# A change to a kernel

A Trainium2 kernel in Tile. Each change is traced through the code before it is run; then its result is given, and at the end why.

## The inputs

From the reference program:

~~~python
D_MODEL = 2048
BATCH = 1
SEQ = 256
DEPTH = 1
D_RNN = 2048
N_RNN_BLOCKS = 8
RNN_BLOCK = D_RNN // N_RNN_BLOCKS
CONV_WIDTH = 4
LRU_C = 8.0
N_Q_HEADS = 32
N_KV_HEADS = 4
HEAD_DIM = 64
Q_GROUP = N_Q_HEADS // N_KV_HEADS
WINDOW = 128
ATTN_BLOCK = 128
ROPE_THETA = 10000.0
D_FF = 4 * D_MODEL
RMS_EPS = 1e-6
NEG_INF = -1e30
IN_SPLITS = (D_RNN, D_RNN, N_Q_HEADS * HEAD_DIM, N_KV_HEADS * HEAD_DIM, N_KV_HEADS * HEAD_DIM, D_MODEL, D_MODEL)
IN_OFFSETS = tuple(int(o) for o in np.cumsum(IN_SPLITS)[:-1])
D_IN = int(sum(IN_SPLITS))
kernel_name = "hybrid_rglru_swa_sink_gated_block"
_drawn_inputs = setup_inputs
def setup_inputs(seed: int = 0) -> dict:
    key = jax.random.key(seed)
    ks = jax.random.split(key, 20)
    f32 = jnp.float32
    L = DEPTH
    def nrm(k, shape, scale):
        return jax.random.normal(k, shape, f32) * scale
    def gain(k):
        return 1.0 + 0.05 * jax.random.normal(k, (L, D_MODEL), f32)
    x = jax.random.normal(ks[0], (BATCH, SEQ, D_MODEL), f32)
    positions = jnp.broadcast_to(jnp.arange(SEQ, dtype=jnp.int32)[None, :], (BATCH, SEQ))
    u = jax.random.uniform(ks[9], (L, D_RNN), f32, 0.9, 0.999)
    a0 = u ** (1.0 / LRU_C)
    lru_lambda = jnp.log(a0) - jnp.log1p(-a0)
    return {
        "x": x,
        "positions": positions,
        "norm_mix_pre": gain(ks[1]),
        "w_in": nrm(ks[2], (L, D_MODEL, D_IN), D_MODEL ** -0.5),
        "conv_w": nrm(ks[3], (L, CONV_WIDTH, D_RNN), CONV_WIDTH ** -0.5),
        "conv_b": nrm(ks[4], (L, D_RNN), 0.01),
        "w_rg_a": nrm(ks[5], (L, N_RNN_BLOCKS, RNN_BLOCK, RNN_BLOCK), RNN_BLOCK ** -0.5),
        "b_rg_a": nrm(ks[6], (L, D_RNN), 0.01),
        "w_rg_x": nrm(ks[7], (L, N_RNN_BLOCKS, RNN_BLOCK, RNN_BLOCK), RNN_BLOCK ** -0.5),
        "b_rg_x": nrm(ks[8], (L, D_RNN), 0.01),
        "lru_lambda": lru_lambda,
        "attn_sinks": nrm(ks[10], (L, N_Q_HEADS), 0.5),
        "w_rnn_proj": nrm(ks[11], (L, D_RNN, D_MODEL), D_RNN ** -0.5),
        "w_attn_proj": nrm(ks[12], (L, N_Q_HEADS * HEAD_DIM, D_MODEL), (N_Q_HEADS * HEAD_DIM) ** -0.5),
        "w_out": nrm(ks[13], (L, D_MODEL, D_MODEL), D_MODEL ** -0.5),
        "norm_mix_post": gain(ks[14]),
        "norm_mlp_pre": gain(ks[15]),
        "w_mlp_up": nrm(ks[16], (L, D_MODEL, D_FF), D_MODEL ** -0.5),
        "w_mlp_down": nrm(ks[17], (L, D_FF, D_MODEL), D_FF ** -0.5),
        "norm_mlp_post": gain(ks[18]),
    }
def setup_inputs(seed=0):
    import zlib
    import numpy as np
    out = dict(_drawn_inputs(seed))
    spreads = {}
    factors = {'b_rg_a': 40.888, 'b_rg_x': 23.429, 'attn_sinks': 3.938}
    for name, (base, spread) in spreads.items():
        noise = np.random.default_rng([zlib.crc32(name.encode()), seed]).standard_normal(out[name].shape)
        drawn = base * np.exp(spread * noise) if base else spread * noise
        out[name] = __import__('jax').numpy.asarray(drawn.astype(out[name].dtype))
    for name, factor in factors.items():
        out[name] = (out[name] * factor).astype(out[name].dtype)
    return out
~~~

## The kernel

This version passes the check below. Parts that the changes do not touch are left out, as marked.

~~~python
from contextlib import ExitStack
import numpy as np
import concourse.bass as bass
import concourse.tile as tile
from concourse import mybir
from concourse.masks import make_identity
F32 = mybir.dt.float32
F32R = mybir.dt.float32r
I32 = mybir.dt.int32
AF = mybir.ActivationFunctionType
ALU = mybir.AluOpType
AX = mybir.AxisListType
P = 128
D = 2048
S = 256
TB = 2
KT = 16
NH, NKV, HD = 32, 4, 64
DFF = 8192
EPS = 1e-6
# ... lines 21 to 27 stand in the diff
    for _ in range(7):
        c = float(np.floor(rest / lsb) * lsb)
        parts.append(c)
# ... lines 31 to 36 stand in the diff
        self.raw, self.parts = {}, {}
# ... lines 38 to 49 stand in the diff
        while self.split < min(n, 2 * len(self.chunks)):
            j = self.split
            if j // 2 in self.sums:
                self.split_sums(j)
                self.split += 2
                continue
            self.load_to(j + 1)
            self.parts[j] = self.two_parts(self.raw.pop(j), j)
            self.split += 1
    def two_parts(self, src, j):
        hi = self.pool.tile([P, 1024], F32R, tag="whi", bufs=WHALF, name=f"whi{j}")
        lo = self.pool.tile([P, 1024], F32R, tag="wlo", bufs=WHALF, name=f"wlo{j}")
        self.pin(self.nc.scalar.copy(hi, src))
        self.pin(self.nc.vector.tensor_tensor(lo, src, hi.bitcast(F32), ALU.subtract))
        return hi, lo
    def split_high(self):
        j = self.split
        self.load_to(j + 1)
        hi = self.pool.tile([P, 1024], F32R, tag="whi", bufs=WHALF, name=f"whi{j}")
        self.pin(self.nc.scalar.copy(hi, self.raw[j]))
        self.split += 1
        self.high.append((j, hi))
        return hi
    def split_low(self):
        j, hi = self.high.pop(0)
        lo = self.pool.tile([P, 1024], F32R, tag="wlo", bufs=WHALF, name=f"wlo{j}")
        self.pin(self.nc.vector.tensor_tensor(lo, self.raw.pop(j), hi.bitcast(F32), ALU.subtract))
        self.parts[j] = hi, lo
    def split_sums(self, j):
# ... lines 79 to 105 stand in the diff
            self.ahead(j)
        else:
# ... lines 108 to 113 stand in the diff
        return self.parts.pop(j)
PRIO = 300
WARM = 10
AHEAD = 6
HELD_LAST = 5
R2_AT = 2
FIRST = 8
def layer(tc, x, few, kx_first, kx_rest, pos_row, gains, w_q, w_xy, w_rg, w_g, w_rp, w_ap, w_out,
          w_up, w_dn, out):
    nc = tc.nc
    ctx = ExitStack()
    enter = ctx.enter_context
    const = enter(tc.tile_pool(name="const", bufs=1))
    big = enter(tc.tile_pool(name="big", bufs=12))
    wpool = enter(tc.tile_pool(name="w", bufs=2))
    psa = enter(tc.tile_pool(name="psa", bufs=2, space=bass.MemoryType.PSUM))
    pairs = [psa, psa]
    mm = nc.tensor.matmul
    chunks = [None] * (FIRST // 2)
    for g in range(NKV):
        chunks += [w_g[16 + 4 * g + i] for i in range(4)]
        chunks += [w_q[4 * g + i] for i in range(4)]
    def xy_chunks(m):
        return [w_xy[4 * m + i] for i in range(4)] + [w_xy[16 + 4 * m + i] for i in range(4)]
    for m in range(4):
        chunks += xy_chunks(m)
        if m < 2:
            chunks += [w_ap[8 * m + i] for i in range(8)]
        if m < 3:
            chunks += [w_rg[m]]
    def four(w, n):
        return [w[4 * n + i] for i in range(4)]
    chunks += four(w_g, 0) + [w_rg[3]] + four(w_g, 1)
    for n in range(4):
        chunks += four(w_rp, n)
# ... lines 149 to 159 stand in the diff
    def flat(t):
        return t.rearrange("p a b c -> p (a b c)")
    ws = Stream(nc, wpool, chunks, lambda name: flat(unit(name, F32)), sums)
    def units(name):
        return [unit(f"{name}{i}") for i in range(4)]
    def bank(pool, name):
        return pool.tile([P, 512], F32, tag=pool.name, name=name)
    waiting = []
    def pump(n=1):
        for _ in range(n):
            while waiting:
                try:
                    next(waiting[0])
                    break
                except StopIteration:
                    waiting.pop(0)
    def pair(name):
        pool = pairs[0]
        pairs.append(pairs.pop(0))
        return pool.tile([P, 2, 2, S], F32, tag="pair" + pool.name, name=name)
    def a_pair(acts, out, prio=0):
        ps = pair("ps")
        def run(j, part, ks=range(8)):
            f, half = j // 2, j % 2
            for k in ks:
                kt = half * 8 + k
                a, w = acts[kt // 4][:, kt % 4], parts[j][part][:, k * P : k * P + P]
                if part:
# ... lines 188 to 191 left out
        at = ws.at
        parts = [ws.half()]
        run(0, 0)
        parts.append(ws.half(False))
        run(1, 0)
        pump()
        parts.append(ws.half(False))
        run(2, 0, (0,))
        run(0, 1)
        ws.ahead(at + 1)
        pump()
        run(1, 1)
        ws.ahead(at + 2)
        run(2, 1)
        parts.append(ws.half(False))
# ... lines 207 to 209 left out
        ws.ahead(at + 3)
        run(3, 0)
        pump()
        with tc.high_priority(prio) if prio else ExitStack():
            nc.scalar.copy(out, ps[:, :, 1, :])
            nc.vector.tensor_tensor(out, ps[:, :, 0, :], out, ALU.add)
    def b_step(banks, acts, kt, hi, lo, last, tbs=(0, 1)):
        a = acts[kt // 4][:, kt % 4]
        first = kt == 0
        nb = len(banks[tbs[0]])
        for tb in tbs:
            t = slice(tb * P, tb * P + P)
            for n in range(nb):
                mm(banks[tb][n], a[:, 0, t], hi[:, n * 512 : n * 512 + 512], start=first, stop=False)
            for n in range(nb):
                mm(banks[tb][n], a[:, 0, t], lo[:, n * 512 : n * 512 + 512], start=False, stop=False)
            for n in range(nb):
                mm(banks[tb][n], a[:, 1, t], hi[:, n * 512 : n * 512 + 512], start=False, stop=last)
    def b_pass512(acts, banks, every=2):
        for j in range(8):
            hi, lo = ws.half()
            for i in range(2):
                c = slice(i * 512, i * 512 + 512)
                b_step([[b] for b in banks], acts, 2 * j + i, hi[:, c], lo[:, c], 2 * j + i == KT - 1)
            if (j + 1) % every == 0:
                pump()
        return banks
    def two_banks(name):
# ... lines 238 to 243 stand in the diff
    psb = ctx_ps.enter_context(tc.tile_pool(name="psb", bufs=2, space=bass.MemoryType.PSUM))
    psm = ctx_ps.enter_context(tc.tile_pool(name="psm", bufs=2, space=bass.MemoryType.PSUM))
    def t2(name, dt=F32):
        return pa.tile([P, 512], dt, tag="t2", bufs=T2, name=name)
    x_v = x.rearrange("(t p) d -> t p d", p=P)
    def quarter(q):
        return slice(q * 512, q * 512 + 512)
    tiny = const.tile([P, 194], F32, name="tiny")
    ifr, sink = [tiny[:, a : a + 32] for a in (0, 32)]
    vec = tiny[:, 64:192].rearrange("p (a b) -> p a b", a=8)
    pos_i = tiny[:, 192:194].bitcast(I32)
    kx, at = [], 0
    for k in range(KT):
        if k % 2 == 0:
            place, at = flat(unit(f"kx{k}", F32)), 0
        n = 512 + S + (KT if k == 0 else 0)
        kx.append(place[:, at : at + n])
        at += n
        (nc.scalar if k in (1, 3) else nc.sync).dma_start(kx[k], kx_rest[k - 1] if k else kx_first)
        if k == 5:
            nc.sync.dma_start(tiny, few)
    gcol = kx[0][:, 512 + S :]
    ws.load_to(FIRST + WRAW)
    x_nat = [[t2("xq") for q in range(4)] for tb in range(TB)]
    for tb in range(TB):
# ... lines 269 to 276 left out
    sq3 = const.tile([P, TB, 5], F32, name="sq3")
# ... lines 278 to 290 left out
    hT = units("hT")
    pin = ws.pin = tc.keep_in_program_order
    def part(k):
        q, i, g, src = k // 4, k % 4, gcol[:, k : k + 1], kx[k][:, 512 : 512 + S]
        pin(nc.scalar.activation(hT[q][:, i, 0, :], src, AF.Copy, scale=g))
        pin(nc.vector.scalar_tensor_tensor(hT[q][:, i, 1, :], src, g, hT[q][:, i, 0, :].bitcast(F32), ALU.mult,
                                           ALU.subtract))
    kv = [bank(psb, f"kv{tb}") for tb in range(TB)]
    def kv_step(kt, hi, lo):
        c, src = quarter(kt % 2), kx[kt][:, 0:512]
        if kt:
            pin(nc.scalar.copy(hi[:, c], src))
        else:
            pin(nc.vector.tensor_copy(hi[:, c], src))
        part(kt)
        pin(nc.vector.tensor_tensor(lo[:, c], src, hi[:, c].bitcast(F32), ALU.subtract))
        for x, w in ((0, hi), (1, hi), (0, lo)):
            for tb in range(TB):
                pin(mm(kv[tb], hT[kt // 4][:, kt % 4, x, tb * P : tb * P + P], w[:, c],
                       start=kt == 0 and w is hi and x == 0, stop=kt == KT - 1 and w is lo))
    def squares(tb):
        for q in range(4):
            x, into = x_nat[tb][q], sq[:, 0, tb, q : q + 1]
            nc.scalar.activation(x, x, AF.Square, accum_out=into)
# ... lines 315 to 323 left out
    def angles():
        pin(nc.vector.tensor_copy(posf, pos_i))
        for tb in range(TB):
            pin(nc.vector.tensor_scalar(ang[:, tb, :], ifr, posf[:, tb : tb + 1], None, ALU.mult))
        pin(nc.vector.tensor_scalar(turns, ang, 1.0 / TWO_PI, None, ALU.mult))
        yield
        pin(nc.vector.tensor_scalar(turns, turns, 12582912.0, 12582912.0, ALU.add, ALU.subtract))
        for i, part in enumerate(two_pi_parts()):
            if i % 3 == 2:
                yield
            pin(nc.vector.scalar_tensor_tensor(ang, turns, -part, ang, ALU.mult, ALU.add))
# ... lines 335 to 343 left out
    for kt in range(KT):
        if kt % 2 == 0:
            halves = [wpool.tile([P, 1024], F32R, tag=tag, bufs=WHALF, name=f"{tag}{kt // 2}") for tag in ("whi", "wlo")]
        kv_step(kt, *halves)
        if kt > 8 and kt % 2:
            next(angle, None)
    sines()
    ws.pin = lambda i: i
    ws.ahead(ws.at - 1)
    r0, r0h = [], []
    rT = pa.tile([P, S], F32, name="rT")
    def first_norm():
        spread = t2("spread")
        for tb in range(TB):
# ... lines 358 to 360 left out
            r0.append(r)
            r0h.append(half)
# ... lines 363 to 366 left out
    def spread_r0(spread):
        pr = bank(psm, "pr")
        for tb in range(TB):
            t = slice(tb * P, tb * P + P)
            mm(pr[:, t], ones, spread[:, t], start=True, stop=True)
        nc.scalar.copy(rT, pr[:, 0:S])
    mask1 = pa.tile([P, S], F32, name="mask1")
    nc.gpsimd.memset(mask1, 0.0)
    nc.gpsimd.affine_select(out=mask1, in_=mask1, compare_op=ALU.is_gt, fill=NEG, base=0, pattern=[[1, S]],
                            channel_multiplier=-1)
    nc.gpsimd.affine_select(out=mask1, in_=mask1, compare_op=ALU.is_ge, fill=NEG, base=P, pattern=[[-1, S]],
                            channel_multiplier=1)
    mask0 = mask1[:, P:S]
    def rope(ps, tb, heads, dsts):
# ... lines 381 to 385 left out
        c3 = cc[:, tb].rearrange("p a b -> p (a b)").unsqueeze(1).to_broadcast([P, heads, HD])
        s3 = ss[:, tb].rearrange("p a b -> p (a b)").unsqueeze(1).to_broadcast([P, heads, HD])
# ... lines 388 to 393 left out
    kT = pa.tile([P, NKV, S], F32, name="kT")
    def keys_values(banks):
        yield
        squares(0)
        yield
        squares(1)
        yield
        spread = first_norm()
        turned = []
        for tb in range(TB):
# ... lines 404 to 407 left out
            turned.append(k2)
            yield
        yield
        for tb, k2 in enumerate(turned):
# ... lines 412 to 414 left out
            nc.scalar.copy(kT[:, :, tb * P : tb * P + P], ps.rearrange("p (g t) -> p g t", g=NKV))
            yield
        spread_r0(spread)
    yatt = []
    def attention(g, banks):
        qT = pa.tile([P, 4, S], F32, tag="qT", bufs=2, name=f"qT{g}")
        for tb in range(TB):
            qr = t2("qr")
            rope(banks[tb], tb, 8, [qr.rearrange("p (h d) -> p h d", h=8)])
            yield
# ... lines 425 to 427 left out
            nc.scalar.copy(qT[:, :, tb * P : tb * P + P], ps.rearrange("p (g t) -> p g t", g=4))
        yatt.append(unit(f"yatt{g}"))
        yield
        sk = sink[:, 8 * g : 8 * g + 8]
        rooms, stats, tiles = {}, {}, {}
        def scores(tb, j, both):
            w = P * (1 + tb)
            per = 512 // w
            if j == 0:
                rooms[tb] = flat(unit("s", F32)).rearrange("p (n c) -> p n c", c=512)
                stats[tb] = pa.tile([P, 4, 8], F32, tag="stat", bufs=3, name="stat")
# ... lines 439 to 446 left out
        def masked(tb, j, both):
            w = P * (1 + tb)
            per = 512 // w
            for par in range(2):
                at = par * 4 + j * per
                s3 = rooms[tb][:, at // per, :].rearrange("p (h k) -> p h k", h=per)
                mk = (mask1 if tb else mask0).unsqueeze(1).to_broadcast([P, per, w])
                nc.vector.scalar_tensor_tensor(s3, both[par].rearrange("p (h k) -> p h k", h=per), HD ** -0.5, mk,
                                               ALU.mult, ALU.add)
                nc.vector.tensor_reduce(stats[tb][:, 0, at : at + per], s3, AX.X, ALU.max)
                tiles[tb].append((s3, at))
# ... lines 458 to 463 left out
        def exponents(tb, which):
            stat = stats[tb]
            per = 512 // (P * (1 + tb))
            for k in which:
                s3, at = tiles[tb][k]
                for i in range(per):
                    c = slice(at + i, at + i + 1)
                    nc.scalar.activation(s3[:, i, :], s3[:, i, :], AF.Exp, bias=stat[:, 1, c],
                                         accum_out=stat[:, 3, c])
        def shares(tb):
# ... lines 474 to 478 left out
            for s3, at in tiles[tb]:
                nc.vector.tensor_tensor(s3, s3, stat[:, 2, at : at + per].unsqueeze(2).to_broadcast([P, per, w]),
                                        ALU.mult)
        pT = {}
        def turn_probs(tb, pars=(0, 1)):
            nk = 1 + tb
            per = 4 // nk
            if tb and 0 in pars:
                rooms["pT"] = flat(unit("pT", F32)).rearrange("p (n c) -> p n c", c=512)
            room_p = rooms["pT"] if tb else rooms[tb][:, 2:4, :]
            for par in pars:
                for kb in range(nk):
                    ps = bank(psb if last_group and tb and par else psm, "pt")
                    for h in range(4):
                        s3, at = tiles[tb][h // per * 2 + par]
                        nc.tensor.transpose(ps[:, h * P : h * P + P], s3[:, h % per, kb * P : kb * P + P], ident)
                    t = room_p[:, par * nk + kb, :]
                    nc.scalar.copy(t, ps)
                    pT[tb, par, kb] = t
        last_group = g == NKV - 1
        one = scores(0, 0, [bank(psm, "sc") for par in range(2)])
        two = scores(1, 0, [bank(psb, "sc") for par in range(2)])
        if not last_group:
            three = scores(1, 1, two_banks("sc"))
        masked(*one)
        maxima(0)
        exponents(0, (0, 1))
        yield
        masked(*two)
        yield
        if last_group:
            yield
# ... lines 511 to 514 left out
        yield
        shares(0)
        exponents(1, (1,))
        yield
        exponents(1, (2, 3))
        yield
        turn_probs(0)
        shares(1)
        yield
        yield
        turn_probs(1, (0,))
        if not last_group:
            yield
        turn_probs(1, (1,))
        yield
        if last_group:
            yield
        for tb in range(TB):
# ... lines 533 to 539 left out
            nc.scalar.copy(hi, p3)
            nc.vector.tensor_tensor(yatt[g][:, :, 1, tb * P : tb * P + P], p3, hi.bitcast(F32), ALU.subtract)
    waiting.append(keys_values(kv))
# ... lines 543 to 545 left out
    for g in range(NKV):
        m1.append(pa.tile([P, TB, 512], F32, tag="m1", bufs=4, name=f"m1{g}"))
        for tb, b in enumerate(b_pass512(hT, two_banks("g"), 1)):
            nc.scalar.activation(m1[g][:, tb], b, AF.Tanh, scale=r0h[tb])
        waiting.append(attention(g, b_pass512(hT, [bank(psb, f"q{tb}") for tb in range(TB)], 1)))
# ... lines 551 to 573 left out
    rst_i = t2("rst_i", I32)[:, 0:S]
    nc.sync.dma_start(rst_i, pos_row.partition_broadcast(P))
    rst = small("rst", [P, S])
    keep = small("keep", [P, S])
# ... lines 578 to 584 left out
    def conv(n, xc):
        p3 = wide(t2("px"))
        a_pair(hT, p3)
        nc.vector.tensor_tensor(p3, p3, rT.unsqueeze(1).to_broadcast([P, 2, S]), ALU.mult)
        x3 = wide(xc)
        for f in range(2):
# ... lines 591 to 593 left out
            for back in (1, 2, 3):
                nc.vector.scalar_tensor_tensor(x3[:, f, back:], p3[:, f, : S - back],
                                               vec[:, 3 - back, c : c + 1], x3[:, f, back:], ALU.mult, ALU.add)
        xs = pa.tile([P, 2, 2, S], F32R, tag="xs", bufs=2, name="xs")
        nc.scalar.copy(xs[:, :, 0, :], x3)
        nc.vector.tensor_tensor(xs[:, :, 1, :], x3, xs[:, :, 0, :].bitcast(F32), ALU.subtract)
        rnn[n] = [xc, xs]
    def gelu(n, th):
        py = t2("py")
        a_pair(hT, wide(py))
        nc.vector.tensor_tensor(wide(py), wide(py), rT.unsqueeze(1).to_broadcast([P, 2, S]), ALU.mult)
        u = t2("u")
        nc.scalar.activation(u, py, AF.Square)
# ... lines 607 to 609 left out
        rnn[n].append(th)
    def gates(m):
        hold = []
        for n in (2 * m, 2 * m + 1):
            hi, lo = ws.half()
            xc, xs, th = rnn.pop(n)
            room = flat(unit("room", F32))
            ga, gx, a, s = [room[:, i * 512 : i * 512 + 512] for i in range(4)]
            for gate, g in enumerate((ga, gx)):
                pg = bank(psg, "pg")
                for f in range(2):
                    for k in range(2):
                        c0 = (gate * 2 + k) * 256 + f * P
                        c = slice(c0, c0 + P)
# ... lines 624 to 626 left out
                        mm(dst, lo[:, c], xs[:, k, 0, :], start=False, stop=k == 1)
# ... lines 628 to 637 left out
            bc = [P, 2, S]
            nc.vector.tensor_tensor(wide(a), wide(a), keep.unsqueeze(1).to_broadcast(bc), ALU.mult)
            nc.vector.tensor_tensor(wide(s), wide(s), rst.unsqueeze(1).to_broadcast(bc), ALU.max)
            nc.scalar.activation(ga, a, AF.Square)
            nc.vector.scalar_tensor_tensor(s, ga, 1.0, s, ALU.add, ALU.mult)
            nc.vector.scalar_tensor_tensor(gx, gx, 1.0, xc, ALU.add, ALU.mult)
            hold.append((n, a, gx, s, th, ga))
        for n, a, gx, s, th, h in hold:
            nc.scalar.activation(s, s, AF.Sqrt, scale=0.25)
        y = unit(f"yrnn{m}")
        yrnn.append(y)
        for n, a, gx, s, th, h in hold:
            nc.vector.tensor_tensor(gx, gx, s, ALU.mult)
            for f in range(2):
                c = slice(f * S, f * S + S)
# ... lines 653 to 656 left out
            nc.scalar.copy(hi, wide(th))
            nc.vector.tensor_tensor(y[:, e : e + 2, 1, :], wide(th), hi.bitcast(F32), ALU.subtract)
    def recur(m):
        room = flat(unit("xct", F32)).rearrange("p (n c) -> p n c", c=512)
        for i in range(2):
            conv(2 * m + i, room[:, i, :])
        for i in range(2):
            gelu(2 * m + i, room[:, 2 + i, :])
    def attn_proj(n):
        for tb, b in enumerate(b_pass512(yatt, two_banks("pp"))):
            m = m1[n][:, tb]
            nc.vector.scalar_tensor_tensor(m, m, 1.0, b, ALU.add, ALU.mult)
    for m in range(4):
        recur(m)
        if m == 0:
            pump(99)
            ctx_ps.close()
            psg = ctx1.enter_context(tc.tile_pool(name="psg", bufs=2, space=bass.MemoryType.PSUM))
            pairs.append(ctx1.enter_context(tc.tile_pool(name="psa2", bufs=1, space=bass.MemoryType.PSUM)))
        if m < 2:
            for i in range(2):
                attn_proj(2 * m + i)
        if m < 3:
            gates(m)
    def g_rnn():
        gs = []
        for b in b_pass512(hT, two_banks("g")):
# ... lines 684 to 691 stand in the diff
                nc.tensor.transpose(ps[:, i * P : i * P + P], g[:, i * P : i * P + P], ident)
            p3 = ps.rearrange("p (a b) -> p a b", a=4)
            t = slice(tb * P, tb * P + P)
            hi = mixT[n][:, :, 0, t]
            nc.scalar.activation(hi, p3, AF.Copy, scale=0.5)
            nc.vector.scalar_tensor_tensor(mixT[n][:, :, 1, t], p3, 0.5, hi.bitcast(F32), ALU.mult, ALU.subtract)
# ... lines 698 to 703 stand in the diff
        while n == 3 and pairs[0] is psa:
            pairs.append(pairs.pop(0))
        for tb, b in enumerate(b_pass512(yrnn, two_banks("pp"))):
            nc.vector.scalar_tensor_tensor(gs[tb], gs[tb], 1.0, b, ALU.add, ALU.mult)
            nc.vector.tensor_tensor(gs[tb], gs[tb], m1[n][:, tb], ALU.add)
        waiting.append(merge(n, gs))
        if n < 2:
            ahead.append(g_rnn())
    pump(99)
    ctx1.close()
    pairs[:] = [psa]
# ... lines 715 to 721 stand in the diff
    x1 = po.tile([P, TB, D], F32, name="x1")
    og = po.tile([P, TB, D], F32, name="og")
    x1_away = away.tile([TB, P, D], F32, name="x1_away")
    acc_away = away.tile([TB, P, D], F32, name="acc_away")
    for tb in range(TB):
        nc.sync.dma_start(x1[:, tb, :], x_v[tb])
    gp = po.tile([P, D], F32, name="gp")
    nc.sync.dma_start(gp, gains[1].partition_broadcast(P))
    g2 = flat(unit("g2", F32))
    nc.sync.dma_start(g2, gains[2].partition_broadcast(P))
    def u2(name):
        return pb.tile([P, 512], F32, tag="u2", bufs=4, name=name)
    def o_pass(acts, banks, n_held):
        for kt in range(KT - n_held):
            hi, lo = ws.half()
            b_step(banks, acts, kt, hi, lo, False)
        return [(kt,) + ws.half(False) for kt in range(KT - n_held, KT)]
    gpg2 = flat(unit("gpg2", F32))
    for q in range(4):
        nc.vector.tensor_tensor(gpg2[:, quarter(q)], gp[:, quarter(q)], g2[:, quarter(q)], ALU.mult)
    xg = [flat(unit(f"xg{tb}", F32)) for tb in range(TB)]
    h2 = [flat(unit(f"h2{tb}", F32)) for tb in range(TB)]
    for tb in range(TB):
# ... lines 745 to 748 left out
    h2T = units("h2T")
    def square(tb, q, b):
        pin(nc.scalar.activation(u2("j"), b, AF.Square, accum_out=sq[:, 1, tb, q : q + 1]))
# ... lines 752 to 754 left out
    held = o_pass(mixT, banks, HELD)
    for tb in range(TB):
        for i in range(2):
            for kt, hi, lo in held:
                b_step({tb: [banks[tb][i]]}, mixT, kt, hi[:, quarter(i)], lo[:, quarter(i)], kt == KT - 1, (tb,))
# ... lines 760 to 765 left out
    ws.ahead(ws.at - 1)
    for tb in range(TB):
# ... lines 768 to 770 left out
    held = o_pass(mixT, banks, HELD)
    ws.split_to(ws.at + 2)
    ws.pin = pin
    def last_step(tb, i, kt, hi, lo):
        a, c = mixT[kt // 4][:, kt % 4], quarter(i)
        for x, w in ((0, hi), (0, lo), (1, hi)):
# ... lines 777 to 780 left out
    def norm(tb, between=lambda: None):
        a, b = [st[:, 4 + 2 * tb + i : 5 + 2 * tb + i] for i in range(2)]
        pin(nc.vector.tensor_reduce(a, sq[:, 1, tb, :], AX.X, ALU.add))
        pin(nc.scalar.activation(b, a, AF.Sqrt, bias=eps, scale=1.0 / D))
        between()
        pin(nc.vector.reciprocal(a, b))
        r1.append(a)
        for q in range(4 - tb):
            scaled(tb, q)
    def turned(tb, q):
        for i in range(4):
            k = 4 * q + i
            pin(nc.tensor.transpose(rooms[tb][q][:, i * P : i * P + P], h2[tb][:, k * P : k * P + P], ident))
    def high(tb, q):
        t = slice(tb * P, tb * P + P)
        p3 = rooms[tb][q].rearrange("p (a b) -> p a b", a=4)
        order["high"] = pin(nc.scalar.copy(h2T[q][:, :, 0, t], p3)).ins
    def low(tb, q):
        t = slice(tb * P, tb * P + P)
        p3 = rooms[tb][q].rearrange("p (a b) -> p a b", a=4)
        order["low"] = pin(nc.vector.tensor_tensor(h2T[q][:, :, 1, t], p3, h2T[q][:, :, 0, t].bitcast(F32),
                                                   ALU.subtract)).ins
# ... lines 803 to 808 left out
    for i in range(2):
        pin(nc.scalar.copy(og[:, 0, quarter(2 + i)], banks[0][i]))
    rooms = [[r[:, i].rearrange("p a b -> p (a b)") for r in (pair("ptr"), pair("ptr")) for i in range(2)],
# ... lines 812 to 816 left out
    halves = [ws.half(False) for j in range(2)]
    begun = [h[0] for h in halves]
    for h in range(2):
# ... lines 820 to 824 left out
        if h == 0:
            begun.append(ws.split_high())
        last_step(1, 1, *held[2 * h + 1])
        low(0, 2 * h)
        if h == 0:
            low(0, 1)
            ws.split_low()
    square(1, 3, banks[1][1])
    norm(1, lambda: low(0, 3))
    for j in range(2):
        begun.append(ws.split_high())
    up_ps = [pair("ps") for p in range(2)]
    def up_step(tb, j, k):
        t = slice(tb * P, tb * P + P)
# ... lines 839 to 842 left out
    for q, n in enumerate((26, 6, 6, 6)):
# ... lines 844 to 848 left out
        if q == 0:
            begun.append(ws.split_high())
# ... lines 851 to 854 left out
        if q == 1:
            ws.split_low()
# ... lines 857 to 862 left out
    for j in range(2):
        ws.split_low()
    ws.pin = lambda i: i
    halves += [ws.half(False) for j in range(4)]
    ws.ahead(ws.at - 1)
    for tb in range(TB):
        for i in range(2):
            q = 2 + i
            late.append((tb, q, banks[tb][i] if tb else og[:, tb, quarter(q)]))
    diag = []
    def up_pair(p, out):
        ps = up_ps[p]
        for j in range(4 * p, 4 * p + 4):
            f, half = j // 2 % 2, j % 2
            kts = range(half * 8, half * 8 + 8)
            if j < 6:
                lo = halves[j][1]
            else:
                hi, lo = ws.half()
# ... lines 882 to 884 left out
            for kt in kts:
                mm(ps[:, f, 1, :], lo[:, kt % 8 * P : kt % 8 * P + P], h2T[kt // 4][:, kt % 4, 0, :], start=False,
                   stop=kt == KT - 1)
            pump()
        with tc.high_priority(PRIO):
            nc.scalar.copy(out, ps[:, :, 1, :])
            nc.vector.tensor_tensor(out, ps[:, :, 0, :], out, ALU.add)
    def residual():
        def after():
            stack = ExitStack()
            for i in order.values():
                stack.enter_context(tc.issue_after(i))
            return stack
        for tb in range(TB):
            for q in range(4):
                c = quarter(q)
                with after():
# ... lines 902 to 906 left out
                    nc.scalar.activation(u2("j"), x1[:, tb, c], AF.Square, accum_out=sq[:, 2, tb, q : q + 1])
                nc.scalar.dma_start(x1_away[tb][:, c], x1[:, tb, c])
                yield
            with after():
                dg = pb.tile([P, P], F32, name=f"dg{tb}")
                nc.vector.tensor_scalar(dg, ident, rms(tb, 2), None, ALU.mult)
                diag.append(dg)
    waiting.append(residual())
    def spread_r2():
        pr = bank(psb, "pr")
        for tb in range(TB):
            mm(pr[:, tb * P : tb * P + P], ones, diag[tb], start=True, stop=True)
        nc.scalar.copy(r2, pr[:, 0:S])
    o_v = out.rearrange("(t p) d -> t p d", p=P)
    def evacuate(p, u, dst):
        nc.vector.scalar_tensor_tensor(wide(u), wide(u), 0.0, r2.unsqueeze(1).to_broadcast([P, 2, S]), ALU.max,
                                       ALU.mult)
        nc.scalar.activation(u, u, AF.Square)
        if p not in SEVEN:
            nc.scalar.copy(dst[:, :, 0, :], wide(u))
            nc.vector.tensor_tensor(dst[:, :, 1, :], wide(u), dst[:, :, 0, :].bitcast(F32), ALU.subtract)
            return
        e = u2("e")
        u4, e4 = [t.rearrange("p (a b) -> p a b", a=4) for t in (u, e)]
        nc.vector.tensor_tensor(e4[:, 0:2], u[:, 0:P].unsqueeze(1).to_broadcast([P, 2, P]), u4[:, 1:3], ALU.subtract)
        nc.vector.tensor_tensor(e4[:, 2], e4[:, 1], u4[:, 1], ALU.subtract)
        nc.vector.tensor_tensor(e4[:, 3], e4[:, 2], u4[:, 3], ALU.add)
        for to, of in ((dst[:, :, 0:3], u4[:, 1:4]), (dst[:, :, 3:7], e4)):
            nc.scalar.copy(to[:, 0], of)
            nc.vector.tensor_tensor(to[:, 1], of, to[:, 0].bitcast(F32), ALU.subtract)
    def product(b, a, w, begun, tail=False, shared=False):
        for i, (x, y) in enumerate(((0, 0), (0, 1), (1, 0))):
            mm(b, a[x], w[y], start=not begun and i == 0, stop=tail and i == 2, skip_group_check=shared)
    LEFT = {"P1": (0, "B11"), "Q3": (6, "B22"), "P2": (2, "B21"), "P6": (5, "T2"), "Q4": (1, "T4"), "Q5": (4, "T1"),
            "N7": (3, "T3")}
    PLACE = {(0, 0): "Q4", (0, 1): "Cs", (1, 0): "P2", (1, 1): "Q3"}
    def down(f, n, uT, held, order, finish, early, between=lambda p: None, behind=lambda: None, closing=False):
        two = [pair(f"s{i}") for i in range(2)]
        banks = {name: two[i // 2][:, i % 2].rearrange("p a b -> p (a b)")
                 for i, name in enumerate(("P1", "P6", "Q5", "N7"))}
        banks.update((name, bank(psb, f"d{name}")) for name in ("P2", "Q3", "Q4", "Cs"))
        begun = set()
        v = nc.vector
        def step(p, i, hi, lo, name, at=0, w=512, into=None):
            tb, n2 = name
            b = into or PLACE[name]
            o = 0 if into else at
            t = slice(tb * P, tb * P + P)
            c = slice(n2 * 512 + at, n2 * 512 + at + w)
            a = uT[p][:, i]
            product(banks[b][:, o : o + w], (a[:, 0, t], a[:, 1, t]), (hi[:, c], lo[:, c]), b in begun,
                    p == PAIRS - 1 and i == 1, w < 512 and not into)
            begun.add(b)
        ready = {}
# ... lines 961 to 967 stand in the diff
                if p == SEVEN[-1]:
                    for name in ((1, 0), (0, 0), (1, 1), (0, 1)):
                        ready[name] = u2("t")
                    x = ready[0, 0]
                    nc.scalar.copy(ready[1, 0], banks["P1"])
                    v.tensor_tensor(x, banks["P6"], ready[1, 0], ALU.add)
                    v.tensor_tensor(ready[1, 1], banks["Q5"], x, ALU.subtract)
                    v.tensor_tensor(x, x, banks["N7"], ALU.subtract)
                    v.tensor_tensor(ready[0, 1], ready[1, 1], banks["N7"], ALU.add)
                    early(ready)
            else:
                for i in range(2):
                    hi, lo = ws.half()
                    for name in order:
                        step(p, i, hi, lo, name)
            between(p)
        parts = []
        if closing:
            for i in range(2):
                parts.append((PAIRS - held - 1, i) + ws.half())
                for name in order[:2]:
                    step(*parts[i], name)
        first = len(parts)
        parts += [(p, i) + ws.half(False) for p in range(PAIRS - held, PAIRS) for i in range(2)]
        behind()
        begun.discard("P1")
        for k, name in enumerate(order):
            todo = parts[first if k < 2 else 0 :]
            b, t = banks[PLACE[name]], ready[name]
            if closing and k == 1:
                a, r = order[-1], slice(256, 512)
                fold = lambda: pin(v.tensor_tensor(ready[a][:, r], banks[PLACE[a]][:, r], ready[a][:, r], ALU.add))
                for e in todo:
                    step(*e, name)
                finish(name, b, t, 0, 512, fold)
            elif closing and k == 3:
                for e in todo:
                    step(*e, name, 0, 256)
                finish(name, b, t, 0, 256)
                for e in todo:
                    step(*e, name, 256, 256, "P1")
                finish(name, banks["P1"], t, 256, 256)
            else:
                for e in todo:
                    step(*e, name)
                finish(name, b, t, 0, 512)
# ... lines 1014 to 1020 stand in the diff
            if f == 0 and p < 2:
                up_pair(p, wide(u))
            else:
                a_pair(h2T, wide(u), PRIO if p == PAIRS - 1 else 0)
            full.append((p, u))
            if f == 0 and p == R2_AT:
                pump(99)
# ... lines 1028 to 1039 stand in the diff
        order = [(1, 1), (1, 0), (0, 0), (0, 1)]
        if f == 0:
            for n in range(2):
                def finish(name, b, t, *part):
                    tb, i = name
                    c = quarter(2 * n + i)
                    nc.vector.tensor_tensor(t, b, t, ALU.add)
                    nc.scalar.dma_start(acc_away[tb][:, c], t)
                down(f, n, uT, 2, order, finish, lambda ready: None)
            continue
        acc = [flat(unit(f"acc{tb}", F32)) for tb in range(TB)]
        for tb in range(TB):
            nc.scalar.dma_start(acc[tb], acc_away[tb])
        x1 = []
        def early(ready):
            for (tb, i), t in ready.items():
                nc.vector.tensor_tensor(t, t, acc[tb][:, quarter(2 * n + i)], ALU.add)
        def behind():
            for tb in range(TB):
                x1.append(flat(unit(f"x1{tb}", F32)))
                with tc.issue_after(ws.latest.ins):
                    nc.sync.dma_start(x1[tb], x1_away[tb])
        def between(p):
# ... lines 1063 to 1070 stand in the diff
            tb, i = name
            q = 2 * n + i
            c = quarter(q)
            a = acc[tb][:, c]
            if n == 0:
                nc.vector.tensor_tensor(a, b, t, ALU.add)
                nc.scalar.activation(t, a, AF.Square, accum_out=sq3[:, tb, q : q + 1])
                return
# ... lines 1079 to 1085 stand in the diff
            if at + w < 512:
                return
            if i:
                r, to = [st[:, 12 + 2 * tb + k : 13 + 2 * tb + k] for k in range(2)]
                pin(nc.vector.tensor_reduce(r, sq3[:, tb, 0 : 4 + tb], AX.X, ALU.add))
                pin(nc.scalar.activation(to, r, AF.Sqrt, bias=eps, scale=1.0 / D))
                pin(nc.vector.reciprocal(r, to))
                scaled[tb] = r
            for tb, qs in {(0, 1): ((0, (2, 0, 1, 3)),), (1, 1): ((1, (2, 0, 1, 3)),)}.get(name, ()):
                for k in qs:
                    c = quarter(k)
                    g = acc[tb][:, c] if k < 2 else last[tb, k - 2]
                    pin(nc.vector.scalar_tensor_tensor(x1[tb][:, c], g, scaled[tb], x1[tb][:, c], ALU.mult, ALU.add))
                    pin((nc.scalar if k % 2 else nc.sync).dma_start(o_v[tb][:, c], x1[tb][:, c]))
        n = 0
# ... lines 1101 to 1107 stand in the diff
    ctx.close()
def lay_out(inp):
    def a_type(w):
        k, n = w.shape
        return np.ascontiguousarray(w.reshape(KT, P, n // P, P).transpose(2, 1, 0, 3)).reshape(n // P, P, 2048)
    def b_type(w, cols):
        k, n = w.shape
        per = 2048 // cols
        t = w.reshape(k // (per * P), per, P, n // cols, cols).transpose(3, 0, 2, 1, 4)
        return np.ascontiguousarray(t).reshape(-1, P, 2048)
    def per_channel(v):
        return v.reshape(KT, P).T
    g = lambda name: np.asarray(inp[name])[0]
    w_in = g("w_in")
    xr, yr, q, kv, gg = np.split(w_in, (2048, 4096, 6144, 6656), axis=1)
    rg = np.stack([g("w_rg_a"), g("w_rg_x")])
    rg = rg.reshape(2, 4, 2, 2, P, 256).transpose(1, 4, 2, 0, 3, 5)
    conv = g("conv_w")
    vecs = [per_channel(conv[k]) for k in range(4)]
    vecs += [per_channel(g(n)) for n in ("conv_b", "b_rg_a", "b_rg_x", "lru_lambda")]
    w_dn = g("w_mlp_down")
    def down(w):
        t = b_type(w, 1024).reshape(2, PAIRS, P, 4, 512)
        for i in SEVEN:
# ... lines 1132 to 1136 left out
    x_t = np.asarray(inp["x"]).reshape(S, KT, P).transpose(1, 2, 0)
# ... lines 1138 to 1140 left out
    return {
        "x": np.asarray(inp["x"]).reshape(S, D),
# ... lines 1143 to 1146 left out
        "pos_row": pos.reshape(S),
# ... lines 1148 to 1158 left out
def kernel(**inputs):
    import concourse.bacc as bacc
    from concourse.bass_utils import run_bass_kernel_spmd
    arrays = {f"in_{n}": np.ascontiguousarray(a) for n, a in lay_out(inputs).items()}
    nc = bacc.Bacc("TRN2", target_bir_lowering=False, num_devices=1, dynamic_dma_scratch_size=1024)
    args = [nc.dram_tensor(n, a.shape, mybir.dt.from_np(a.dtype), kind="ExternalInput").ap()
            for n, a in arrays.items()]
    args.append(nc.dram_tensor("out_0", (S, D), F32, kind="ExternalOutput").ap())
# ... lines 1167 to 1169 left out
    return r.results[0]["out_0"].reshape(1, S, D)
~~~

## The check

Each version is built for the chip and then run in the instruction-level simulator with its race detector on. The run must end, and the outputs must be finite and agree with the reference within bounds. A version can fail by a data race, a semaphore race, a deadlock, NaN or inf, wrong values, a read of memory that it has not written, or a refusal by the build. The simulator fills memory that was never written with NaN and refuses most reads of bytes that still belong to an earlier tile. Tile gives a tile its slot at its first write; tiles of one tag take their slots in the order in which the code first writes them, while other ready work may be reordered; a deadlock over slots is found when the kernel is built.

## Change 1, to the kernel above

~~~diff
--- before.py
+++ after.py
@@ -21,7 +21,10 @@
 NEG = -1e30
 TWO_PI = 6.283185307179586476925286766559
 WRAW, WHALF, T2, HELD = 4, 6, 8, 4
-SEVEN = (0, 2, 4, 6, 8, 10, 12)
+SEVEN = (0, 1, 3, 4, 6, 7, 9, 10, 12)
+SUMMED = (4, 7, 10)
+SUMS_FIRST = (0, 3, 6, 9)
+APART = (6, 7, 9, 10, 12)
 PAIRS = 16
 def two_pi_parts():
     parts, lsb, rest = [], 2.0 ** -3, TWO_PI
@@ -31,6 +34,13 @@
         rest -= c
         lsb *= 2.0 ** -6
     return parts
+def right_sums(v, a, b, t):
+    l, r = slice(0, 512), slice(512, 1024)
+    one, two = t[:, 0:1024], t[:, 1024:1536]
+    v.tensor_tensor(one.rearrange("p (a b) -> p a b", a=2), b[:, l].unsqueeze(1).to_broadcast([P, 2, 512]),
+                    a.rearrange("p (a b) -> p a b", a=2), ALU.add)
+    v.tensor_tensor(b[:, l], t[:, l], a[:, r], ALU.add)
+    v.tensor_tensor(two, b[:, l], b[:, r], ALU.add)
 class Stream:
     def __init__(self, nc, pool, chunks, room, sums):
         self.nc, self.pool, self.chunks, self.room, self.sums = nc, pool, chunks, room, sums
@@ -38,12 +48,15 @@
         self.loaded = self.split = self.at = FIRST
         self.pin = lambda i: i
         self.high = []
+        self.summed, self.put_off, self.last_sums, self.now = {}, [], -1, FIRST
+        self.side = []
     def load_to(self, n):
         while self.loaded < min(n, 2 * len(self.chunks)):
             j = self.loaded
             c = slice(j % 2 * 1024, j % 2 * 1024 + 1024)
             t = self.pool.tile([P, 1024], F32, tag="wraw", bufs=WRAW, name=f"wraw{j}")
-            self.latest = self.nc.sync.dma_start(t, self.chunks[j // 2][:, c])
+            summed = j % 2 and self.summed.get(j // 2)
+            self.latest = self.nc.sync.dma_start(t, summed[1] if summed else self.chunks[j // 2][:, c])
             self.raw[j] = t
             self.loaded += 1
     def split_to(self, n):
@@ -79,27 +92,41 @@
         self.load_to(j + 2)
         v = self.nc.vector
         a, b = self.raw.pop(j), self.raw.pop(j + 1)
-        t = self.room(f"t{j}")[:, 0:1536]
-        hi, lo = [self.room(f"t{part}{j}").bitcast(F32R)[:, 0:1536] for part in ("hi", "lo")]
-        one, two, l, r = t[:, 0:1024], t[:, 1024:1536], slice(0, 512), slice(512, 1024)
-        v.tensor_tensor(one.rearrange("p (a b) -> p a b", a=2), b[:, l].unsqueeze(1).to_broadcast([P, 2, 512]),
-                        a.rearrange("p (a b) -> p a b", a=2), ALU.add)
-        v.tensor_tensor(b[:, l], t[:, l], a[:, r], ALU.add)
-        v.tensor_tensor(two, b[:, l], b[:, r], ALU.add)
-        ahi, alo = self.two_parts(a, j)
-        bhi, blo = self.two_parts(b, j + 1)
-        self.nc.scalar.copy(hi, t)
-        v.tensor_tensor(lo, t, hi.bitcast(F32), ALU.subtract)
+        summed = self.summed.get(j // 2)
+        if summed:
+            t = self.room("second")[:, 0:1536]
+            self.nc.gpsimd.dma_start(t, summed[0])
+        else:
+            t = self.sums_room("t")
+            right_sums(v, a, b, t)
+        (ahi, alo), (bhi, blo) = self.two_parts(a, j), self.two_parts(b, j + 1)
+        l, r = slice(0, 512), slice(512, 1024)
         parts = {"B11": (ahi[:, l], alo[:, l]), "B22": (ahi[:, r], alo[:, r]), "T2": (bhi[:, l], blo[:, l]),
                  "B21": (bhi[:, r], blo[:, r])}
-        for i, name in enumerate(("T1", "T3", "T4")):
-            c = slice(i * 512, i * 512 + 512)
-            parts[name] = hi[:, c], lo[:, c]
         self.parts[j] = parts
+        def split():
+            hi, lo = [self.sums_room(n).bitcast(F32R) for n in ("thi", "tlo")]
+            self.nc.scalar.copy(hi, t)
+            v.tensor_tensor(lo, t, hi.bitcast(F32), ALU.subtract)
+            for i, name in enumerate(("T1", "T3", "T4")):
+                c = slice(i * 512, i * 512 + 512)
+                parts[name] = hi[:, c], lo[:, c]
+        self.put_off.append((self.last_sums, split))
+        self.last_sums = j
+        self.settle()
+    def settle(self):
+        while self.put_off and self.put_off[0][0] < self.now:
+            self.put_off.pop(0)[1]()
+    def begin(self):
+        self.now = self.at
+        self.settle()
+        if self.side and next(self.side[0], self) is self:
+            self.side.pop(0)
     def ahead(self, j):
         self.split_to(j + AHEAD)
         self.load_to(max(FIRST, j + WHALF) + WRAW)
     def half(self, run_ahead=True):
+        self.begin()
         j = self.at
         self.at += 1
         if run_ahead:
@@ -108,6 +135,7 @@
             self.split_to(j + 1)
         return self.parts.pop(j)
     def seven(self):
+        self.begin()
         j = self.at
         self.at += 2
         self.ahead(j)
@@ -149,11 +177,12 @@
         if n < 2:
             chunks += four(w_g, n + 2)
     chunks += [w_out[i] for i in range(16)]
-    sums = set()
+    sums, summed = set(), []
     for f in range(2):
         chunks += [w_up[32 * f + i] for i in range(32)]
         for n in range(2):
             sums.update(len(chunks) + i for i in SEVEN)
+            summed += [len(chunks) + i for i in SUMMED]
             chunks += [w_dn[(2 * f + n) * PAIRS + i] for i in range(PAIRS)]
     def unit(name, dt=F32R):
         return big.tile([P, 4, 2, S], dt, tag="U8", name=name)
@@ -238,6 +267,20 @@
         room = pair(name)
         return [room[:, tb].rearrange("p a b -> p (a b)") for tb in range(TB)]
     order = {}
+    away = enter(tc.tile_pool(name="away", bufs=1, space=bass.MemoryType.DRAM))
+    for c in summed:
+        ws.summed[c] = [away.tile([P, n], F32, name=f"away{n}{c}") for n in (1536, 1024)]
+    def sums_ahead(c, first, second, room):
+        w = flat(unit("early", F32))
+        nc.gpsimd.dma_start(w, chunks[c])
+        for _ in range(first):
+            yield
+        t = room()
+        right_sums(nc.vector, w[:, 0:1024], w[:, 1024:2048], t)
+        nc.gpsimd.dma_start(ws.summed[c][0], t)
+        nc.gpsimd.dma_start(ws.summed[c][1], w[:, 1024:2048])
+        for _ in range(second):
+            yield
     ctx1 = ExitStack()
     pa = ctx1.enter_context(tc.tile_pool(name="pa", bufs=1))
     ctx_ps = ExitStack()
@@ -684,8 +727,9 @@
             gs.append(t2("g2"))
             nc.scalar.activation(gs[-1], b, AF.Tanh, scale=r0h[len(gs) - 1])
         return gs
-    mixT = units("mixT")
+    mixT = []
     def merge(n, gs):
+        mixT.append(unit(f"mixT{n}"))
         for tb, g in enumerate(gs):
             ps = bank(psg, "ptr")
             for i in range(4):
@@ -698,6 +742,7 @@
             yield
     ahead = [g_rnn()]
     gates(3)
+    ws.side += [sums_ahead(c, 5, 4, lambda: flat(unit("early_t", F32))[:, 0:1536]) for c in summed[:6]]
     ahead.append(g_rnn())
     for n in range(4):
         gs = ahead.pop(0)
@@ -715,7 +760,6 @@
     ctx2 = ExitStack()
     pb = ctx2.enter_context(tc.tile_pool(name="pb", bufs=1))
     psb = ctx2.enter_context(tc.tile_pool(name="psb2", bufs=4, space=bass.MemoryType.PSUM))
-    away = ctx2.enter_context(tc.tile_pool(name="away", bufs=1, space=bass.MemoryType.DRAM))
     r2 = pb.tile([P, S], F32, name="r2")
     ctx3 = ExitStack()
     po = ctx3.enter_context(tc.tile_pool(name="po", bufs=1))
@@ -961,7 +1005,13 @@
         for p in range(PAIRS - held - closing):
             if p in SEVEN:
                 parts = ws.seven()
-                for name, (i, w) in LEFT.items():
+                names = list(LEFT)
+                if p in SUMS_FIRST:
+                    names.sort(key=lambda name: LEFT[name][1] not in ("T1", "T3", "T4"))
+                else:
+                    names.sort(key=lambda name: LEFT[name][1] in ("T1", "T3", "T4"))
+                for name in names:
+                    i, w = LEFT[name]
                     product(banks[name], (uT[p][:, 0, i], uT[p][:, 1, i]), parts[w], name in begun,
                             p == SEVEN[-1] and (name in ("P1", "P6", "Q5", "N7") or closing and name == PLACE[order[-1]]))
                     begun.add(name)
@@ -1014,7 +1064,9 @@
         ws.ahead(ws.at - 1)
     for f in range(2):
         uT = {}
-        rooms = [unit(f"uT{f}{i}") for i in range((PAIRS - len(SEVEN) + 1) // 2)]
+        rooms = []
+        if f:
+            ws.side += [sums_ahead(c, 9, 6, lambda: ws.sums_room("t")) for c in summed[9:]]
         full = []
         for p in range(PAIRS):
             u = u2("u")
@@ -1028,12 +1080,21 @@
                 spread_r2()
                 ctx3.close()
                 pc = ctx2.enter_context(tc.tile_pool(name="pc", bufs=1))
+                ws.sums_room = lambda tag: pc.tile([P, 1536], F32, tag=tag, name=tag)
+                ws.side += [sums_ahead(c, 7, 4, lambda: ws.sums_room("t")) for c in summed[6:9]]
             if f == 1 or p >= R2_AT:
                 for q, u in full:
-                    if q in SEVEN:
-                        uT[q] = pc.tile([P, 2, 7, P], F32R, tag="seven", bufs=len(SEVEN), name=f"seven{f}{q}")
+                    if q in APART:
+                        uT[q] = flat(unit(f"seven{f}{q}"))[:, 0 : 14 * P].rearrange("p (a b c) -> p a b c", a=2, b=7)
+                    elif q in SEVEN:
+                        uT[q] = pc.tile([P, 2, 7, P], F32R, tag="seven", bufs=len(SEVEN) - len(APART),
+                                        name=f"seven{f}{q}")
+                    elif q == PAIRS - 1:
+                        uT[q] = pc.tile([P, 2, 2, S], F32R, tag="plain", name=f"plain{f}")
                     else:
                         i = sum(k not in SEVEN for k in range(q))
+                        if i % 2 == 0:
+                            rooms.append(unit(f"uT{f}{i}"))
                         uT[q] = rooms[i // 2][:, 2 * (i % 2) : 2 * (i % 2) + 2]
                     evacuate(q, u, uT[q])
                 full.clear()
@@ -1063,8 +1124,8 @@
             if p < 4:
                 c = quarter(p)
                 nc.sync.dma_start(g3[:, c], gains[3][c].partition_broadcast(P))
-            if p in (3, 5, 7, 9):
-                tb, q = divmod((p - 3) // 2, 2)
+            if p in (2, 5, 8, 11):
+                tb, q = divmod(p // 3, 2)
                 c = quarter(q)
                 nc.vector.tensor_tensor(acc[tb][:, c], acc[tb][:, c], g3[:, c], ALU.mult)
         def finish(name, b, t, at, w, fold=lambda: None):
@@ -1079,7 +1140,9 @@
             p = slice(at, at + w)
             k = q + (at > 0)
             pin(nc.vector.tensor_tensor(a[:, p], b[:, 0:w], t[:, p], ALU.add))
-            pin(nc.scalar.activation(spare[:, p], a[:, p], AF.Square, accum_out=sq3[:, tb, k : k + 1]))
+            if not spare:
+                spare.append(flat(unit("spare", F32)))
+            pin(nc.scalar.activation(spare[0][:, p], a[:, p], AF.Square, accum_out=sq3[:, tb, k : k + 1]))
             pin(nc.vector.tensor_tensor(t[:, p], a[:, p], g3[:, q * 512 + at : q * 512 + at + w], ALU.mult))
             last[tb, i] = t
             fold()
@@ -1101,7 +1164,7 @@
         down(f, n, uT, 2, order, finish, early)
         n = 1
         last, scaled = {}, {}
-        spare = flat(unit("spare", F32))
+        spare = []
         g3 = flat(unit("g3", F32))
         down(f, n, uT, 2, [(0, 0), (0, 1), (1, 0), (1, 1)], finish, early, between, behind, True)
     ctx2.close()
~~~

### Trace

1. Hunks in order.
- Constants: SEVEN grows from 7 to 9 entries; SUMMED, SUMS_FIRST and APART are new.
- `right_sums` holds the three adds on slices of a, b and t.
- Stream gains `summed`, `put_off`, `side` and `now`; `load_to` may load the second half from a DRAM tile.
- `split_sums` takes `t` from unit "second" (tag U8) or from `sums_room("t")`, and defers the split into "thi"/"tlo".
- `half` and `seven` call `begin`.
- `summed` collects chunk numbers.
- The `away` pool moves up; `sums_ahead` issues gpsimd DMAs and uses U8 units "early" and "early_t".
- `mixT` units are made inside `merge`; six side items are added after `gates(3)`.
- The seven-product loop sorts its names.
- uT rooms move: APART into U8 units, four sevens and "plain" into `pc`, the rest paired in `rooms`.
- `between` uses p in (2, 5, 8, 11); `spare` becomes lazy.

2. Are the sums still the same? Old and new code have the same three adds: `one` = b.l + a.l and b.l + a.r, then b.l = t.l + a.r, then two = b.l + b.r. The order is kept. In the early path w[:, 0:1024] is a and w[:, 1024:2048] is b, and the DMA writes t and the altered b to `away`. `load_to` fetches the altered b for odd j, while even j still loads a. The values agree.

3. Are the `away` tiles written before they are read? Chunk counts: 4 + 32 = 36, the m loop adds 17 + 17 + 9 + 8 to give 87, then 9 gives 96, 24 gives 120, w_out gives 136, and w_up gives 168. The down groups start at 168, 184, 232 and 248. So `summed` is 172, 175, 178, 188, 191, 194, 236, 239, 242, 252, 255, 258. An item of (5, 4) takes 10 calls of `begin`, so six take 60. From the list's filling there are 8 + 16 + 16 + 8 + 8 = 56 halves before `o_pass`, so the sixth issues its DMAs on call 56 and ends at call 60. The first load of a summed half is j = 345, well over sixty halves later. For items 6 to 8, three times 12 calls is 36 against 52 halves left in f = 0. For 9 to 11, 48 calls against 64. Each write precedes its read in program order, and the tile dependence orders the pair. This closes.

4. Do the deferred splits come in time? For p = 0, `last_sums` is -1 and the split runs at once. For p = 1 (j = 338) the entry holds 336, so `begin` with now = 338 runs it before the parts are popped. For p = 3 the entry holds 338, run at p = 2's first half (340), after the matmuls of p = 1 are written. For p = 4 (344) the entry holds 342, run at 344. Each "thi" of one buffer is reused only after its readers are in the program. No missing key appears.

5. Are the new engine uses legal? The gpsimd DMAs move F32 between DRAM and SBUF without cast, which the Trainium skill's DMA page permits on the GpSimd queue; PSUM is not touched. `tensor_tensor` sees the same operand shapes as before.

6. Space in `pc`: before, seven tiles of 2*7*128*4 = 7168 bytes, 49 KiB. Now 4*7 KiB + 4 KiB "plain" + three 6 KiB tiles = 50 KiB. Growth is 1 KiB; the full total cannot be formed because the constants' lines are left out.

7. U8 slots, bufs=12, during the merge: hT 4, yrnn 4, early and early_t 2, mixT0 and mixT1 by the last `g_rnn`. That is exactly 12, and hT dies at the end of that pass before mixT2 is written. Closes.

8. U8 slots in the up loop of f = 0. h2T takes 4 and must live on, since f = 1 calls `a_pair(h2T, ...)`. Non-SEVEN p are 2, 5, 8, 11, 13, 14, 15; 15 goes to "plain". Indices 0 to 5 open rooms at i = 0, 2, 4: 3 units. The sides of items 6 to 8 end by p = 11, when 4 + 4 (sevens 6, 7, 9, 10) + 2 rooms + early = 11. Then seven 12 and room three bring the count to 4 + 5 + 3 = 12. The early unit is gone by then, so this loop fits.

9. Does anything else take a U8 slot inside `down` for f = 0? `split_sums` has `t = self.room("second")[:, 0:1536]` for a summed chunk, and `ws` was built with `lambda name: flat(unit(name, F32))`, so this is tag U8. Run it: p = 0, j = 336, `ahead` splits to 342; p = 1, j = 338, splits to 344; p = 2, j = 340, `split_to(346)` reaches 344, chunk 172, in `summed`. The gpsimd DMA is then the first write of "second", a thirteenth live unit.

10. Can one of the twelve be released before it? The five sevens and three rooms are read by `down(f, n, uT, ...)` for n = 0 and again for n = 1, since `uT` is built once per f; even uT[2] is read at p = 2 of n = 1. h2T is read throughout the up loop of f = 1. All of these readers follow chunk 172. The products T1, T3 and T4 of p = 4 need the split of "second", and the later matmuls into their banks (Q5, N7 and Q4) queue behind them on TensorE.

11. Cross-check against the older version: rooms were (16 - 7 + 1) // 2 = 5, the sums' rooms "t", "thi", "tlo" took 3, h2T 4, total 12. It filled the pool exactly. The new layout moved those three to `pc`, but spent them, net, on 8 uT units instead of 5, leaving none for "second".

12. In f = 1 h2T is dead during `down`, so eight uT units, two acc and "second" make 11 there; that place alone would not stop it.

13. Weighing: data flow, deferral and DRAM order close. The slot count does not: "second" waits for a slot whose release stands behind readers that wait for "second". Pool tiles of one tag are taken in written order, so no reordering helps. The forecast is a deadlock over U8 slots, found at build, on every schedule.

Verdict before the run: it deadlocks (chance of passing: 6 in 100).

### Result

The version deadlocked.

~~~text
DeadlockException: Deadlock detected!
Tile second_8772 (needed by I-8773, InstDMACopy from kernel.py::98) is waiting for a slot of tag 'U8' of pool 'big' (bufs=12); all of that tag's slots are held by h2T0_6270, h2T1_6271, h2T2_6272, h2T3_6273, seven010_8182, seven012_8381, seven06_7762, seven07_7871, seven09_8073, uT00_7353, uT02_7974, uT04_8484.
Tile t_8963 (needed by I-8964, InstTensorTensor from kernel.py::40) is waiting for a slot of tag 't' (without tag= or offset=, a tile's tag is its name) of pool 'pc' (bufs=1); all of that tag's slots are held by t_8847.
Tile wraw358_8975 (needed by I-8976, InstDMACopy from kernel.py::59) is waiting for a slot of tag 'wraw' of pool 'w' (bufs=4); all of that tag's slots are held by wraw354_8898, wraw355_8900, wraw356_8918, wraw357_8936.
If the tiles on a line above must be live at the same time, raise bufs= for their tag or give some of them another tag.
  line 1230, in kernel: with tile.TileContext(nc) as tc:
~~~

## Trying a fix

Steps 9 and 10 found it: `second_8772` is the thirteenth live `U8` tile beside `h2T`, five sevens and three rooms in 12 slots. "t" (`t_8963`) and "wraw" (`wraw358_8975`) queue behind it. A repair must place fetched sums outside `big`; `sums_room("t")` adds no space.

~~~diff
--- before.py
+++ after.py
@@ -95,5 +95,5 @@
         summed = self.summed.get(j // 2)
         if summed:
-            t = self.room("second")[:, 0:1536]
+            t = self.sums_room("t")
             self.nc.gpsimd.dma_start(t, summed[0])
         else:
~~~

No `down` of f = 0 then takes a U8 slot, and h2T plus eight uT units fit in 12. The single "t" is safe in order: each earlier deferred split is written before the next sums tile, for instance 342's at 340, before 344's fetch, and 344's at 344, before 348's sums. `pc` does not grow from this patch. Left are the later gpsimd DMAs and the values, neither yet shown by a run. Chance of passing: 77 in 100.

The patched version passed the check.

The run confirms that no `U8` tile is missing once `second` is gone, and that the space in `pc`, the later gpsimd DMAs and the values pass; the patched version was not run on a chip. The patch cures the fault for the check. It gives up an overlap: the fetch of a summed chunk now waits until the previous split has read the one slot of "t". The early sums through `away` stay. The "must" before the patch is too strong: moving one of the eight `uT` units out of `big` would also free a slot for `second`, if space for it were found elsewhere.

## Why change 1 failed

The rule that decides the case is that a tile takes its slot at its first write, as the check's text says, and the slot comes free only when the tile's readers are done, which is how Tile releases tiles. A wait for a slot cannot end if every tile that holds one has a reader that itself waits, directly or not, for the tile that asks. Before the change `h2T`, five rooms and the three sums tiles filled the twelve slots, and a later sums tile took a slot that an earlier one released, whose readers did not wait for the later tile.

On a chip. The build stops while the instructions are being ordered, so no program exists and nothing reaches a chip.

The trace in hindsight. Steps 8 to 10 decided it. The chunk numbers (172, 175, 178 and on), the 56 halves and the 10, 12 and 16 calls recount correctly.

Step 12 is false in "two acc and "second" make 11 there": that holds for n = 0 of f = 1, but in n = 1 `g3` is live as well, so eight `uT` units, two `acc`, `g3` and `second` make 12, which still fits.

The space in `pc` (step 6) could not be totalled from the printed lines; the patched version, with the same `pc` tiles, shows that it fits.

To carry over. When a change adds tiles to a tag or moves them between pools, list per tag the units live at the tightest point, including any that a helper takes through a passed-in allocator such as `room`, and check whether their last readers stand behind the tile that asks for one slot more.
